# A change to a kernel

A Trainium2 kernel in raw Bass. Each change is traced through the code before it is run; then its result is given, and at the end why.

## The inputs

From the reference program:

~~~python
D_MODEL = 1024
BATCH = 1
SEQ = 256
DEPTH = 1
DEC_BATCH = 8
DEC_SEQ = 1
PAST_LEN = 2048
PAGE_SIZE = 128
N_META = 16
D_MIX = 2 * D_MODEL
D_SSM = D_MIX // 2
D_CONF = D_MIX - D_SSM
SSD_HEAD_DIM = 64
SSD_HEADS = D_SSM // SSD_HEAD_DIM
SSD_GROUPS = 2
SSD_STATE = 128
SSD_CONV = 4
SSD_CONV_DIM = D_SSM + 2 * SSD_GROUPS * SSD_STATE
CHUNK = 128
CONF_WIDTH = 31
N_EXPERTS = 32
TOP_K = 4
D_FF = D_MODEL
SWIGLU_LIMIT = 7.0
SWIGLU_ALPHA = 1.702
MOE_BLOCK = 128
EPS = 1e-5
D_IN_PROJ = D_SSM + SSD_CONV_DIM + SSD_HEADS + 2 * D_CONF
kernel_name = 'hymba_ssd_conformer_moe_step'
F32 = jnp.float32
~~~

The reference program's inputs, by name, type and shape:

~~~text
x_prompt: float32 [1, 256, 1024]
x_sample: float32 [8, 1, 1024]
state_ssm: float32 [1, 8, 16, 64, 128]
state_ssd_conv: float32 [1, 8, 3, 1536]
state_conf_conv: float32 [1, 8, 30, 1024]
meta_tokens: float32 [16, 1024]
g_mix: float32 [1, 1024]
w_in: float32 [1, 1024, 4624]
conv_ssd_w: float32 [1, 4, 1536]
conv_ssd_b: float32 [1, 1536]
dt_bias: float32 [1, 16]
a_log: float32 [1, 16]
d_skip: float32 [1, 16]
g_ssd_norm: float32 [1, 1024]
conv_conf_w: float32 [1, 31, 1024]
conv_conf_b: float32 [1, 1024]
ln_conf_g: float32 [1, 1024]
ln_conf_b: float32 [1, 1024]
w_out: float32 [1, 2048, 1024]
g_ffn: float32 [1, 1024]
w_router: float32 [1, 1024, 32]
b_router: float32 [1, 32]
w_gate: float32 [1, 32, 1024, 1024]
b_gate: float32 [1, 32, 1024]
w_up: float32 [1, 32, 1024, 1024]
b_up: float32 [1, 32, 1024]
w_down: float32 [1, 32, 1024, 1024]
b_down: float32 [1, 32, 1024]
g_final: float32 [1024]
~~~

## The kernel

This version passes the check below. Parts that the changes do not touch are left out, as marked.

~~~python
from contextlib import ExitStack
import concourse.bass as bass
from concourse import mybir
from concourse.alu_op_type import AluOpType as ALU
F32 = mybir.dt.float32
I32 = mybir.dt.int32
U32 = mybir.dt.uint32
ACT = mybir.ActivationFunctionType
AX = mybir.AxisListType.X
P = 128
D = 1024
KT = D // P
META, SEQ, NB = 16, 256, 8
TP = META + SEQ
T = TP + NB
TN = SEQ + NB
HEADS, HD, NST, GROUPS = 16, 64, 128, 2
HPG = HEADS // GROUPS
XBC = D + 2 * GROUPS * NST
XT_ = XBC // P
CW, SW = 31, 4
NE, TOPK = 32, 4
CAP = 128
HALF = 64
OVER = (TN * TOPK) // (CAP + 1)
EPS = 1e-5
LIMIT, ALPHA = 7.0, 1.702
FAR = 4096.0
COL_Z, COL_X, COL_DT, COL_VAL, COL_GATE = 0, D, D + XBC, D + XBC + HEADS, 2 * D + XBC + HEADS
X_TILE, Z_TILE, TILES = 2 * KT, 2 * KT + XT_, 3 * KT + XT_
NCH = TILES // 4
TILE_COLS = ([c + P * m for m in range(KT) for c in (COL_VAL, COL_GATE)] + [COL_X + P * m for m in range(XT_)]
             + [COL_Z + P * m for m in range(KT)])
VEC_PARTS = (("gmx", KT), ("gxb", XT_), ("gsn", KT), ("gcb", KT), ("glg", KT), ("glb", KT), ("gff", KT), ("gxw", SW * XT_),
             ("cw", KT * CW), ("wdt", KT * HEADS), ("wr", KT * NE), ("brt", NE), ("dtb", HEADS), ("aneg", HEADS), ("dsk", KT))
VEC_AT, VECS = {}, 0
# ... lines 37 to 39 left out
def build(nc, I, O):
    ctx = ExitStack()
    with ctx:
        def sb(name, n, dt=F32):
            return ctx.enter_context(nc.sbuf_tensor(name, [P, n], dt))
        def sem(name):
            return ctx.enter_context(nc.semaphore(name))
        def view(t, off, *dims):
            n = 1
            for d in dims:
                n *= d
            a = t[:, off:off + n]
            if len(dims) == 1:
                return a
            names = "abc"[:len(dims)]
            return a.rearrange("p (" + " ".join(names) + ") -> p " + " ".join(names),
                               **dict(zip(names, dims)))
        def flat(ap):
            names = " ".join("abcd"[:len(ap.shape) - 1])
            return ap.rearrange(f"p {names} -> p ({names})")
        def bc(ap, axis, n):
            a = ap.unsqueeze(axis)
            s = list(a.shape)
            s[axis] = n
            return a.to_broadcast(s)
        PIECE = 2 * D
        NP = 12
        ring = sb("ring", NP * PIECE)
        extra = sb("extra", 4 * PIECE)
        acts = sb("acts", 16400)
        small = sb("small", 4000)
        ps = ctx.enter_context(nc.psum_tensor("ps", [P, 8, 512], F32))
        PAD = CW - 1 - META
        uT = view(acts, 0, KT, T)
# ... lines 74 to 94 left out
        NST_IN = 4
        state = [view(ring, 8192 + D * s, HEADS, HD) for s in range(NST_IN)]
        so = [0]
        def sm(*dims):
            n = 1
            for d in dims:
                n *= d
            v = view(small, so[0], *dims)
            so[0] += n
            return v
        ident, tri, tri_s, ones, mean_w = sm(P), sm(P), sm(P), sm(P), sm(P)
        vecs = sm(VECS)
        def vec(name, *dims):
            a = vecs[:, VEC_AT[name][0]:VEC_AT[name][1]]
            if not dims:
                return a
            names = "ab"[:len(dims)]
            return a.rearrange("p (" + " ".join(names) + ") -> p " + " ".join(names), **dict(zip(names, dims)))
        gmx, gxb, gsn, gcb, glg, glb, gff = (vec(n) for n in ("gmx", "gxb", "gsn", "gcb", "glg", "glb", "gff"))
        xw, cw = vec("gxw", SW, XT_), vec("cw", KT, CW)
        wdt, wr = vec("wdt", KT, HEADS), vec("wr", KT, NE)
        brt, dtb, aneg, dsk = vec("brt"), vec("dtb"), vec("aneg"), vec("dsk")
        dtt, dta, dtw, dte, dtd = sm(4, HEADS), sm(4, HEADS), sm(4, HEADS), sm(4, HEADS), sm(4, HEADS)
        acum = sm(2, HEADS)
        dec, cdec = sm(HEADS), sm(HEADS)
        sgt = sm(2, T)
        stat = sm(4, 4)
        sdt = sm(KT, NB)
        xsmp, xsprod = sm(XT_, NB, SW), sm(XT_, NB, SW)
        xtail = sm(XT_, SW - 1 + NB)
        decd, decb = sm(NB, HEADS), sm(NB, HEADS)
        rstd3 = sm(TN)
        eps_c = sm(1)
        assert so[0] <= 4000, so[0]
        xrstd = sgt[:, 1, :]
        rstd = sgt[:, 0, :][:, 0:TN]
        rstd2 = sgt[:, 1, :][:, 0:TN]
        ge, sig = view(extra, 0, D), view(extra, 1024, D)
        ue, hdn = view(extra, 2048, D), view(extra, 3072, D)
        xg, ys = view(extra, 4096, D), view(extra, 5120, D)
        xT, hT_e = view(extra, 6144, D), view(extra, 7168, D)
        brow = view(acts, 0, D)
        oh = view(acts, D, HALF)
        pick = view(acts, D + HALF, NE + 2)
        slot_id = view(acts, D + HALF + NE + 2, 2)
        SG = view(acts, D + 256, TN)
        S = view(acts, 9872, 3, CAP)
        xn = view(acts, 10928, 3, D)
        m0 = 3072
        Pm = view(acts, m0, 2, TN)
        gp = view(acts, m0 + 2 * TN, TN)
        iota_f = view(acts, m0 + 1816, P)
        c0 = 5312
        slotp, gates = view(acts, c0, 3, NE + 2), view(acts, c0 + 102, 3, NE + 2)
        logit, top8 = view(acts, c0 + 204, 3, NE), view(acts, c0 + 300, 3, 8)
        topf, topw = view(acts, c0 + 324, 3, TOPK), view(acts, c0 + 336, 3, TOPK)
        eq, mask = view(acts, c0 + 348, TOPK, NE), view(acts, c0 + 476, 3, NE)
        tmp96 = view(acts, c0 + 572, 3, NE)
        cntf, nbo, cum = view(acts, c0 + 668, NE), view(acts, c0 + 700, NE), view(acts, c0 + 732, NE)
        ole, oe, ob = view(acts, c0 + 764, OVER, NE), view(acts, c0 + 1020, OVER + 1), view(acts, c0 + 1029, OVER)
        oslot = view(acts, c0 + 1037, 3)
        topi = view(acts, c0 + 1040, 3, 8).bitcast(U32)
        otab = view(acts, c0 + 1064, OVER + 1).bitcast(I32)
        zero32 = view(acts, c0 + 1073, NE)
        cnti = view(acts, c0 + 1111, NE + 2).bitcast(I32)
        rsum, nmax = view(acts, c0 + 1105, 3), view(acts, c0 + 1108, 3)
        hout = view(acts, 0, 3, D)
        gfin = view(acts, 7792, D)
        hsq = view(acts, 7792 + 1024, D)
        names = ("consts x_lo x_hi vec_loaded sq_a sq_v stat_mm xr_ready uT_ready win_done gsig_ready glu_done csmp_loaded xsmp_loaded "
                 "dt_mm dt_v dt_exp dt_ready ctap_ready conv_done xtap_ready xtail_out xconv_done xs_pre xa_ready z_out "
                 "acum_mm meta_v meta_exp decb_ready xtok_mm xdt_ready cb_mm acb_mm d_ready e_ready ce_ready m_ready xdec_ready "
# ... lines 167 to 170 left out
                 "rows_zeroed rows_loaded ys_zeroed late_loaded xg_done sg_tr pick_done gp_ready sc_done gate_done g_ready hdn_ready "
                 "y_back p_ready acc_done s_ready sig_ready gate_used piece_used o_tab f_ready f_out f_rd iota_ready").split()
        ev = {n: sem(n) for n in names}
        landed = [sem(f"pair_landed{i}") for i in range(NP // 2)]
        win_landed = [sem(f"win_landed{i}") for i in range(5)]
        st_in = [sem(f"state_landed{s}") for s in range(NST_IN)]
        sh_out = [sem(f"state_out{s}") for s in range(NST_IN)]
        block = ctx.enter_context(nc.Block())
        WIN_BUF = (0, 1, 2, 3, 4, 0, 1, 2, 3)
        WIN_PLACE = ((extra, 0), (extra, 4096), (ring, 16384), (ring, 20480), (ring, 12288))
        def win(c):
            t, o = WIN_PLACE[WIN_BUF[c]]
            return view(t, o, KT, 512)
        def win_row(c):
            t, o = WIN_PLACE[WIN_BUF[c]]
            return view(t, o, KT * 512)
        def tile_bank(j):
            return 3 * (j % 2) if j >= Z_TILE else j % 6
        def wout(q):
            return view(ring if q < 4 else extra, (16384 if q < 4 else 0) + (q % 4) * PIECE, 2, D)
        def wout_row(q):
            return view(ring if q < 4 else extra, (16384 if q < 4 else 0) + (q % 4) * PIECE, PIECE)
        def piece(p):
            return view(ring, p * PIECE, 2, D)
        def pair_row(q):
            return view(ring, 2 * q * PIECE, 2 * PIECE)
        expert_w = I["w_experts"]
        def expert_pair(e, q):
            return expert_w[bass.ds(e, 1), q].rearrange("o p n -> p (o n)")
        tok = [(0, P), (P, P), (2 * P, NB)]
        NR = CW - 1
        CONV_SETS = ((0, 1), (2, 3), (4, 5, 6, 7))
        ROUNDS = NR * len(CONV_SETS)
        UNIT_R = ((71, 72, 74, 75), (75, 76, 78, 79), (79, 80, 82, 83), (83, 84, 86, 87))
        UNIT_Z = (2, 4, 5, 7, 8)
        @block.sync
        def _(sp):
            for h, e_ in enumerate(("x_lo", "x_hi")):
                sp.dma_start(flat(xT_in[:, 4 * h:4 * h + 4, :]), I["x_cm"][:, 4 * T * h:4 * T * (h + 1)]).then_inc(ev[e_], 16)
            def load_win(c):
                sp.dma_start(win_row(c), I["w_in_t"][c]).then_inc(win_landed[WIN_BUF[c]], 16)
            def load_wout(q, landed_):
                sp.dma_start(wout_row(q), I["w_out_t"][q]).then_inc(landed_, 16)
            def prefetch(q):
                sp.dma_start(pair_row(q), expert_pair(0, q)).then_inc(landed[q], 16)
            def load_state(b):
                sp.dma_start(flat(state[b % NST_IN]), I["state_t"][b]).then_inc(st_in[b % NST_IN], 16)
# ... lines 218 to 261 left out
            sp.wait_ge(ev["wo_mm"], KT)
            prefetch(4)
            prefetch(5)
            sp.wait_ge(ev["rows_zeroed"], 1)
            sp.dma_start(brow[64:64 + NE, :], I["b_gate"]).then_inc(ev["rows_loaded"], 16)
            sp.dma_start(brow[96:96 + NE, :], I["b_up"]).then_inc(ev["rows_loaded"], 16)
            sp.wait_ge(ev["ys_zeroed"], 1)
            for h in range(2):
                sp.dma_start(ys[HALF * h:HALF * h + NE, 0:512], I["b_down"][:, 512 * h:512 * (h + 1)]
                             ).then_inc(ev["y_back"], 16)
            sp.dma_start(gfin, I["g_final"].partition_broadcast(P)).then_inc(ev["late_loaded"], 16)
            with sp.Fori(0, NE - 1) as i:
                sp.wait_ge(ev["gate_used"], i + 1)
                for q in range(2):
                    sp.dma_start(pair_row(q), expert_pair(i + 1, q)).then_inc(landed[q], 16)
                for q in range(2, NP // 2):
                    sp.wait_ge(ev["piece_used"], i * 8 + 2 * q - 2)
                    sp.dma_start(pair_row(q), expert_pair(i + 1, q)).then_inc(landed[q], 16)
            sp.wait_ge(ev["o_tab"], 1)
            n_over = sp.value_load(otab[0:1, OVER:OVER + 1], min_val=0, max_val=OVER)
            with sp.Fori(0, OVER) as j:
                with sp.If(j < n_over):
                    e = sp.value_load(otab[0:1, bass.ds(j, 1)], min_val=0, max_val=NE - 1)
                    sp.wait_ge(ev["piece_used"], j * 8 + NE * 8)
                    for q in range(NP // 2):
                        sp.dma_start(pair_row(q), expert_pair(e, q)).then_inc(landed[q], 16)
# ... lines 288 to 295 left out
        def _(g):
# ... lines 297 to 304 left out
            nc.gpsimd.memset(stat, 1.0)
            nc.gpsimd.memset(eps_c, EPS)
            nc.gpsimd.memset(cbuf[:, :, 0:PAD], 0.0).then_inc(ev["consts"], 1)
            g.wait_ge(ev["kept_out"], 64)
            g.wait_ge(ev["conv_done"], 1)
            nc.gpsimd.iota(iota_f, [[1, P]], base=0, channel_multiplier=0,
                           allow_small_or_imprecise_dtypes=True).then_inc(ev["iota_ready"], 1)
            g.wait_ge(ev["wo_used"], 1)
            nc.gpsimd.memset(ys[:, 0:512], 0.0).then_inc(ev["ys_zeroed"], 1)
            g.wait_ge(ev["yvar_mm"], 1)
            g.drain()
            nc.gpsimd.iota(slot_id, [[HALF, 2]], base=0, channel_multiplier=1, allow_small_or_imprecise_dtypes=True)
# ... lines 317 to 324 left out
        def _(a):
# ... lines 326 to 336 left out
            def gate_out(m):
                a.wait_ge(ev["win_done"], 2 * m + 2)
                if m >= 2:
                    a.wait_ge(ev["glu_done"], m - 1)
                act(sgt[:, m % 2, :], ps[:, tile_bank(2 * m + 1), 0:T], ACT.Sigmoid).then_inc(ev["gsig_ready"], 1)
            def first_wide_tap(m):
                a.wait_ge(ev["glu_done"], m + 1)
                act(conv[:, m, 0:SEQ], cbuf[:, m, 0:SEQ], ACT.Identity, scale=cw[:, m, 0:1], bias=gcb[:, m:m + 1]
                    ).then_inc(ev["ctap_ready"], 1)
# ... lines 346 to 362 left out
            def narrow_first(x):
                b_ = tile_bank(X_TILE + x)
                a.wait_ge(ev["win_done"], X_TILE + x + 1)
                act(xtail[:, x, :], ps[:, b_, TP - (SW - 1):T], ACT.Copy)
                if x == 0:
                    a.wait_ge(ev["xsmp_loaded"], 16)
                act(xsmp[:, x, :, SW - 1], ps[:, b_, TP:T], ACT.Copy).then_inc(ev["xtail_out"], 1)
                act(xa[:, x, 0:TP], ps[:, b_, 0:TP], ACT.Identity, scale=xw[:, SW - 1, x:x + 1], bias=gxb[:, x:x + 1]
                    ).then_inc(ev["xtap_ready"], 1)
            def narrow_silu(x):
                a.wait_ge(ev["xconv_done"], x + 1)
                act(xa[:, x, 0:TP], xa[:, x, 0:TP], ACT.Silu).then_inc(ev["xa_ready"], 1)
# ... lines 375 to 386 left out
            def z_tiles(first, last):
                for z in range(first, last):
                    a.wait_ge(ev["win_done"], Z_TILE + z + 1)
                    act(zT[:, z, :], ps[:, tile_bank(Z_TILE + z), 0:TN], ACT.Silu).then_inc(ev["z_out"], 1)
# ... lines 391 to 433 left out
            for j, (c, r) in enumerate(tok):
                act(xn[0:r, j, :], ps[0:r, 2 * j:2 * j + 2, :].rearrange("p a b -> p (a b)"), ACT.Copy,
                    scale=stat[0:r, 1, j:j + 1]).then_inc(ev["xn_ready"], 1)
            a.wait_ge(ev["nm_ready"], 1)
            for j, (c, r) in enumerate(tok):
                act(topw[0:r, j, :], top8[0:r, j, 0:TOPK], ACT.Exp, bias=nmax[0:r, j:j + 1],
                    accum_out=rsum[0:r, j:j + 1])
                a.drain()
            act(stat[:, 3, 0:3], stat[:, 0, 0:3], ACT.Copy).then_inc(ev["topexp"], 1)
            def inputs_out(i2):
                for b in range(2):
                    a.wait_ge(ev["xg_done"], i2 + 1 + b)
                    act(xg[:, 512 * b:512 * (b + 1)], ps[:, 4 + b, :], ACT.Copy).then_inc(ev["xg_out"], 1)
            def sigmoid(i2):
                for b in range(2):
                    a.wait_ge(ev["g_ready"], i2 + 1 + b)
                    act(sig[:, 512 * b:512 * (b + 1)], ge[:, 512 * b:512 * (b + 1)], ACT.Sigmoid, scale=ALPHA
                        ).then_inc(ev["sig_ready"], 1)
            def hidden_out(i2):
                for b in range(2):
                    a.wait_ge(ev["ht_done"], i2 + 1 + b)
                    act(hT_e[:, 512 * b:512 * (b + 1)], ps[:, b, :], ACT.Copy).then_inc(ev["ht_ready"], 1)
            def output_out(n):
                a.wait_ge(ev["piece_used"], n * 8 + 8)
                for b in range(2):
                    act(ys[:, 512 * b:512 * (b + 1)], ps[:, 4 + b, :], ACT.Copy).then_inc(ev["y_back"], 1)
            def gates_out(n):
                a.wait_ge(ev["pick_done"], n + 1)
                act(gp, ps[:, 7, 0:TN], ACT.Copy).then_inc(ev["gp_ready"], 1)
            inputs_out(0)
            with a.Fori(0, NE) as i:
                sigmoid(i * 2)
                gates_out(i)
                inputs_out(i * 2 + 2)
                hidden_out(i * 2)
                output_out(i)
            a.wait_ge(ev["o_tab"], 1)
            n_over = a.value_load(otab[0:1, OVER:OVER + 1], min_val=0, max_val=OVER)
            with a.Fori(0, OVER) as j:
                with a.If(j < n_over):
                    inputs_out(j * 2 + 2 * (NE + 1))
                    sigmoid(j * 2 + 2 * NE)
                    gates_out(j + NE)
                    hidden_out(j * 2 + 2 * NE)
                    output_out(j + NE)
            for j, (c, r) in enumerate(tok):
                a.wait_ge(ev["h_tr"], j + 4)
# ... lines 481 to 487 left out
        def _(v):
            V = nc.vector
            TT, TS, STT = V.tensor_tensor, V.tensor_scalar, V.scalar_tensor_tensor
# ... lines 491 to 499 left out
            def wide_conv(first, last):
                for q in range(first, last):
                    tiles, k = CONV_SETS[q // NR], 1 + q % NR
                    if k == 1:
                        v.wait_ge(ev["ctap_ready"], tiles[-1] + 1)
                    for m in tiles:
                        STT(conv[:, m, 0:SEQ], cbuf[:, m, k:k + SEQ], cw[:, m, k:k + 1], conv[:, m, 0:SEQ], ALU.mult, ALU.add)
                    v.drain()
            def glu(m):
                if m == 0:
                    v.wait_ge(ev["csmp_loaded"], 16)
                    v.wait_ge(ev["consts"], 1)
                v.wait_ge(ev["gsig_ready"], m + 1)
                val = ps[:, tile_bank(2 * m), :]
                TT(cbuf[:, m, PAD:PAD + TP], val[:, 0:TP], sgt[:, m % 2, 0:TP], ALU.mult)
                TT(csmp[:, m, :, CW - 1], val[:, TP:T], sgt[:, m % 2, TP:T], ALU.mult).then_inc(ev["glu_done"], 1)
# ... lines 516 to 605 left out
            def rows_of_chunk(n, r, g_):
                v.wait_ge(ev["xtok_mm"], n + 1)
                for h in range(2):
                    TT(xdt[0:r, 8 * h:8 * h + 8, :], ps[0:r, 1 + h, :].rearrange("p (h d) -> p h d", h=HPG),
                       bc(dtt[0:r, g_, 8 * h:8 * h + 8], 2, HD), ALU.mult)
                V.tensor_copy(flat(btok[0:r]), ps[0:r, 7, 0:256]).then_inc(ev["xdt_ready"], 1)
# ... lines 612 to 661 left out
            def decode(b):
                s = state[b % NST_IN]
                v.wait_ge(st_in[b % NST_IN], 16 * (b // NST_IN + 1))
                TT(s, s, bc(decb[:, b, :], 2, HD), ALU.mult)
                v.drain()
                v.wait_ge(ev["sbc_mm"], b + 1)
                for g_ in range(GROUPS):
                    half = flat(s[:, 8 * g_:8 * g_ + 8, :])
                    h = STT(half, ps[:, 3 + 2 * (b % 2) + g_, :], xa[:, KT + g_, TP + b:TP + b + 1], half, ALU.mult, ALU.add)
                h.then_inc(ev["sh_new"], 1)
# ... lines 672 to 755 left out
            def choose_slots(col):
                for j, (c, r) in enumerate(tok):
                    h = TS(S[0:r, j, :], iota_f[0:r, :], slotp[0:r, j, bass.ds(col, 1)], None, ALU.is_equal)
                return h
            def choose_bias(col):
                return V.tensor_copy(oh, pick[:, bass.ds(col, 1)].to_broadcast([P, HALF]))
# ... lines 762 to 789 left out
            def take_inputs(i2):
                for b in range(2):
                    v.wait_ge(ev["xt_done"], i2 + 1 + b)
                    TT(xT[:, 512 * b:512 * (b + 1)].rearrange("p (c h s) -> p c h s", c=4, h=2),
                       ps[:, 2 + b, :].rearrange("p (c h s) -> p c h s", c=4, h=2),
                       bc(gff.rearrange("p (h c) -> p c h", h=2), 3, HALF), ALU.mult).then_inc(ev["xt_ready"], 1)
            def add_back(n):
                for m in range(4):
                    v.wait_ge(ev["sc_done"], n + m + 1)
                    both = accT.rearrange("p (h m) t -> p m h t", h=2)[:, m]
                    TT(both, ps[:, 6:8, 0:TN], both, ALU.add).then_inc(ev["acc_done"], 1)
            def gate_in(n):
                for b in range(2):
                    v.wait_ge(ev[("gate_done", "gate_used")[b]], n + 1)
                    TS(ge[:, 512 * b:512 * (b + 1)], ps[:, b, :], LIMIT, None, ALU.min).then_inc(ev["g_ready"], 1)
            def hidden(n, i2):
                v.wait_ge(ev["piece_used"], n * 8 + 4)
                for b in range(2):
                    u, g_ = ue[:, 512 * b:512 * (b + 1)], ge[:, 512 * b:512 * (b + 1)]
                    TS(u, ps[:, 2 + b, :], LIMIT, -LIMIT, ALU.min, ALU.max)
                    v.drain()
                    STT(u, u, 1.0, g_, ALU.add, ALU.mult)
                    v.drain()
                    v.wait_ge(ev["sig_ready"], i2 + 1 + b)
                    TT(hdn[:, 512 * b:512 * (b + 1)], u, sig[:, 512 * b:512 * (b + 1)], ALU.mult
                       ).then_inc(ev["hdn_ready"], 1)
# ... lines 816 to 822 left out
            with v.Fori(0, NE) as i:
                add_back(i * 4)
                gate_in(i)
                v.wait_ge(ev["xg_done"], i * 2 + 2)
                choose_slots(i + 2).then_inc(ev["s_ready"], 1)
                v.wait_ge(ev["gp_ready"], i + 1)
                for b in range(2):
                    h = STT(Pm[:, b, :], ps[:, 6, 0:TN], slot_id[:, b:b + 1], gp, ALU.is_equal, ALU.mult)
                h.then_inc(ev["p_ready"], 1)
                choose_bias(i + 2).then_inc(ev["oh_ready"], 1)
                hidden(i, i * 2)
                take_inputs(i * 2 + 2)
            add_back(NE * 4)
            n_over = v.value_load(otab[0:1, OVER:OVER + 1], min_val=0, max_val=OVER)
# ... lines 837 to 871 left out
        def _(pe):
            MM = nc.tensor.matmul
            def TR(out, in_):
                r = in_.shape[0]
                return nc.tensor.transpose(out, in_, ident[0:r, 0:r])
# ... lines 877 to 914 left out
            def chunk_rows(n, c, r):
                pe.wait_ge(ev["xa_ready"], XT_)
                if n:
                    pe.wait_ge(ev["xdt_ready"], n)
                if n:
                    pe.wait_ge(ev["hT_ready"], 3 if n == 1 else 5)
                for m in range(KT):
                    TR(ps[0:r, 1 + m // 4, P * (m % 4):P * (m % 4 + 1)], xa[:, m, c:c + r])
                for g_ in range(GROUPS):
                    h = TR(ps[0:r, 7, P * g_:P * (g_ + 1)], xa[:, KT + g_, c:c + r])
                h.then_inc(ev["xtok_mm"], 1)
# ... lines 926 to 964 left out
            def spread(b):
                if b >= 2:
                    pe.wait_ge(ev["sh_new"], b - 1)
                for g_ in range(GROUPS):
                    h = MM(ps[:, 3 + 2 * (b % 2) + g_, :], ident[0:NB, b:b + 1].to_broadcast([NB, P]),
                           dtx[0:NB, 8 * g_:8 * g_ + 8, :].rearrange("p h d -> p (h d)"), start=True, stop=True)
                h.then_inc(ev["sbc_mm"], 1)
            def sample_y(b):
                pe.wait_ge(ev["sh_new"], b + 1)
                for m in range(KT):
                    h = MM(ps[:, 7, NB * m + b:NB * m + b + 1], state[b % NST_IN][:, 2 * m:2 * m + 2, :].rearrange("p h d -> p (h d)"),
                           xa[:, KT + 2 + m // 4, TP + b:TP + b + 1], start=True, stop=True)
                h.then_inc(ev["sh_y"], 1)
            def conf_tiles(first, last):
                for m in range(first, last):
                    for k in range(KT):
                        if m == 0:
                            pe.wait_ge(ev["conf_ready"], k + 1)
                        h = MM(ps[:, m, 0:TN], wout(4 + k // 2)[:, k % 2, P * m:P * (m + 1)], conv[:, k, :],
                               start=(k == 0), stop=False, skip_group_check=True)
                return h
# ... lines 986 to 1019 left out
            conf_tiles(6, 8).then_inc(ev["wo_used"], 1)
# ... lines 1021 to 1046 left out
            def halves(bank):
                return [ps[HALF * h:HALF * (h + 1), bank, :] for h in range(2)]
            def gather(n):
                for b in range(n):
                    for j, (c, r) in enumerate(tok):
                        for h_, dst in enumerate(halves(4 + b)):
                            h = MM(dst, S[0:r, j, HALF * b:HALF * (b + 1)], xn[0:r, j, 512 * h_:512 * (h_ + 1)],
                                   start=(j == 0), stop=(j == 2))
                    h.then_inc(ev["xg_done"], 3 - n)
            def turn(n, src, bank, done):
                for b in range(n):
                    for c in range(4):
                        h = TR(ps[:, bank + b, P * c:P * (c + 1)], src[:, 512 * b + P * c:512 * b + P * (c + 1)])
                    h.then_inc(done, 3 - n)
            def bias(bank, row):
                for h_, dst in enumerate(halves(bank)):
                    MM(dst, oh[row:row + NE, :], brow[row:row + NE, 512 * h_:512 * (h_ + 1)],
                       start=True, stop=False, skip_group_check=True)
            def piece_products(p, b, src, bank, fresh, i16):
                pe.wait_ge(landed[p // 2], i16)
                hs = []
                for k in range(2):
                    kk = 2 * (p % 4) + k
                    o = 512 * b + P * (kk % 4) + HALF * (kk // 4)
                    for h_, dst in enumerate(halves(bank + b)):
                        hs.append(MM(dst, src[:, o:o + HALF], piece(p)[:, k, 512 * h_:512 * (h_ + 1)],
                                     start=(fresh and kk == 0), stop=(kk == KT - 1), skip_group_check=True))
                return hs[0], hs[-1]
            def scatter(n, m, n4):
                if m:
                    pe.wait_ge(ev["acc_done"], n4 + m)
                for b in range(n):
                    for h_ in range(2):
                        rows = slice(HALF * h_, HALF * (h_ + 1))
                        h = MM(ps[:, 6 + h_, 0:TN], ys[rows, 512 * b + P * m:512 * b + P * (m + 1)], Pm[rows, b, :],
                               start=(b == 0), stop=(b == n - 1))
                h.then_inc(ev["sc_done"], 1)
            def pick_slots():
                for row in (0, NE):
                    for h_, dst in enumerate(halves(6 + row // NE)):
                        h = MM(dst[:, 0:TN], oh[row:row + NE, :], SG[row:row + NE, :], start=True, stop=True)
                h.then_inc(ev["pick_done"], 1)
            def by_width(count, what):
                with pe.If(count < HALF + 1):
                    what(1)
                with pe.Else():
                    what(2)
            def count_of(i):
                return pe.value_load(cnti[0:1, bass.ds(i, 1)], min_val=0, max_val=TN)
# ... lines 1096 to 1105 left out
            h.then_inc(ev["sg_tr"], 1)
            pe.wait_ge(ev["xg_out"], 2)
            by_width(first, lambda n: turn(n, xg, 2, ev["xt_done"]))
            pe.wait_ge(ev["rows_loaded"], 32)
            def gate_of(n, i16, then):
                for p in range(4):
                    _, h = piece_products(p, 0, xT, 0, False, i16)
                    if p == 3:
                        h.then_inc(ev["gate_done"], 1)
                    then(n, p)
            def up_of(n, i16, n4):
                if n == 2:
                    bias(1, 64)
                    bias(3, 96)
                    for p in range(4):
                        _, h = piece_products(p, 1, xT, 0, False, i16)
                    h.then_inc(ev["gate_used"], 1)
                for p in range(4, 8):
                    for b in range(n):
                        h0, h = piece_products(p, b, xT, 2, False, i16)
                        if n == 1 and p == 4:
                            h0.then_inc(ev["gate_used"], 1)
                    h.then_inc(ev["piece_used"], 1)
                    if p == 5:
                        pe.wait_ge(ev["acc_done"], n4 + 4)
                        pick_slots()
            def turn_hidden(n, i2):
                for b in range(n):
                    pe.wait_ge(ev["hdn_ready"], i2 + 1 + b)
                    for c in range(4):
                        h = TR(ps[:, b, P * c:P * (c + 1)], hdn[:, 512 * b + P * c:512 * b + P * (c + 1)])
                    h.then_inc(ev["ht_done"], 3 - n)
            def down_of(n, i2, i16):
                for p in range(8, NP):
                    for b in range(n):
                        if p == 8:
                            pe.wait_ge(ev["ht_ready"], i2 + 1 + b)
                        _, h = piece_products(p, b, hT_e, 4, True, i16)
                    h.then_inc(ev["piece_used"], 1)
            with pe.Fori(0, NE) as i:
                former, count, following = count_of(i), count_of(i + 1), count_of(i + 2)
                pe.wait_ge(ev["oh_ready"], i + 1)
                pe.wait_ge(ev["xt_ready"], i * 2 + 2)
                bias(0, 64)
                bias(2, 96)
                def former_rows(n, p):
                    if p == 0:
                        pe.wait_ge(ev["p_ready"], i + 1)
                        pe.wait_ge(ev["y_back"], i * 2 + 32)
                    scatter(n, p, i * 4)
                by_width(former, lambda n: gate_of(n, i * 16 + 16, former_rows))
                by_width(count, lambda n: up_of(n, i * 16 + 16, i * 4))
                pe.wait_ge(ev["s_ready"], i + 2)
                by_width(following, lambda n: gather(n))
                by_width(count, lambda n: turn_hidden(n, i * 2))
                pe.wait_ge(ev["xg_out"], i * 2 + 4)
                def turn_following(n):
                    if n == 2:
                        pe.wait_ge(ev["hdn_ready"], i * 2 + 2)
                    turn(n, xg, 2, ev["xt_done"])
                by_width(following, turn_following)
                by_width(count, lambda n: down_of(n, i * 2, i * 16 + 16))
                pe.wait_ge(ev["ht_ready"], i * 2 + 2)
            pe.wait_ge(ev["p_ready"], NE + 1)
            pe.wait_ge(ev["y_back"], NE * 2 + 32)
            def last_rows(n):
                for m in range(4):
                    scatter(n, m, NE * 4)
# ... lines 1174 to 1176 left out
            with pe.Fori(0, OVER) as j:
                with pe.If(j < n_over):
                    pe.wait_ge(ev["s_ready"], j + NE + 2)
                    gather(2)
                    pe.wait_ge(ev["xg_out"], j * 2 + 2 * (NE + 2))
                    turn(2, xg, 2, ev["xt_done"])
                    pe.wait_ge(ev["xt_ready"], j * 2 + 2 * (NE + 2))
                    bias(0, 64)
                    bias(2, 96)
                    gate_of(2, j * 16 + 16 * (NE + 1), lambda n, p: None)
                    pe.wait_ge(ev["acc_done"], j * 4 + 4 * (NE + 1))
                    up_of(2, j * 16 + 16 * (NE + 1), j * 4 + 4 * NE)
                    turn_hidden(2, j * 2 + 2 * NE)
                    down_of(2, j * 2 + 2 * NE, j * 16 + 16 * (NE + 1))
                    pe.wait_ge(ev["p_ready"], j + NE + 2)
                    pe.wait_ge(ev["y_back"], j * 2 + NE * 2 + 34)
                    for m in range(4):
# ... lines 1194 to 1199 left out
_INS = ["x_cm", "vecs", "w_in_t", "w_out_t", "csmp_in", "xsmp_in", "state_t", "b_gate", "b_up", "b_down", "g_final", "w_experts"]
_OUTS = {"y_p": (1, SEQ, D), "y_s": (NB, 1, D), "ssm_p_t": (P, D), "ssd_p_t": (P, XT_ * (SW - 1 + NB)),
         "conf_p_t": (P, KT, CW - 1), "ssm_s_t": (NB, P, D), "ssd_s_t": (P, XT_ * NB * SW), "conf_s_t": (P, KT * NB * CW)}
def _channels(a):
    a = a.reshape(a.shape[:-1] + (a.shape[-1] // P, P))
    return a.transpose((a.ndim - 1, a.ndim - 2) + tuple(range(a.ndim - 2)))
def kernel(**inputs):
# ... lines 1207 to 1234 left out
    for name in _INS:
        a = _np.ascontiguousarray(laid[name])
        arrays[f"in_{name}"] = a
        ins[name] = nc.dram_tensor(f"in_{name}", a.shape, _mybir.dt.from_np(a.dtype), kind="ExternalInput").ap()
    for name, shape in _OUTS.items():
        outs[name] = nc.dram_tensor(f"out_{name}", shape, F32, kind="ExternalOutput").ap()
# ... lines 1241 to 1252 left out
~~~

## The check

Each version is built for the chip and then run in the instruction-level simulator with its race detector on. The run must end, and the outputs must be finite and agree with the reference within bounds. A version can fail by a data race, a semaphore race, a deadlock, NaN or inf, wrong values, a read of memory that it has not written, or a refusal by the build. The simulator fills memory that was never written with NaN and refuses most reads of bytes that still belong to an earlier tile.

## Change 1, to the kernel above

~~~diff
--- before.py
+++ after.py
@@ -63,11 +63,11 @@
             s[axis] = n
             return a.to_broadcast(s)
         PIECE = 2 * D
-        NP = 12
-        ring = sb("ring", NP * PIECE)
+        NP, SLOTS = 12, 16
+        main = sb("main", NP * PIECE + 16400)
+        ring, acts = main, main[:, NP * PIECE:NP * PIECE + 16400]
         extra = sb("extra", 4 * PIECE)
-        acts = sb("acts", 16400)
-        small = sb("small", 4000)
+        small = sb("small", 4040)
         ps = ctx.enter_context(nc.psum_tensor("ps", [P, 8, 512], F32))
         PAD = CW - 1 - META
         uT = view(acts, 0, KT, T)
@@ -114,18 +114,18 @@
         xw, cw = vec("gxw", SW, XT_), vec("cw", KT, CW)
         wdt, wr = vec("wdt", KT, HEADS), vec("wr", KT, NE)
         brt, dtb, aneg, dsk = vec("brt"), vec("dtb"), vec("aneg"), vec("dsk")
+        stat, eps_c = sm(4, 4), sm(1)
+        route = so[0]
         dtt, dta, dtw, dte, dtd = sm(4, HEADS), sm(4, HEADS), sm(4, HEADS), sm(4, HEADS), sm(4, HEADS)
         acum = sm(2, HEADS)
         dec, cdec = sm(HEADS), sm(HEADS)
         sgt = sm(2, T)
-        stat = sm(4, 4)
         sdt = sm(KT, NB)
         xsmp, xsprod = sm(XT_, NB, SW), sm(XT_, NB, SW)
         xtail = sm(XT_, SW - 1 + NB)
         decd, decb = sm(NB, HEADS), sm(NB, HEADS)
         rstd3 = sm(TN)
-        eps_c = sm(1)
-        assert so[0] <= 4000, so[0]
+        assert so[0] <= 4040 and route + 1150 + D <= 4040, so[0]
         xrstd = sgt[:, 1, :]
         rstd = sgt[:, 0, :][:, 0:TN]
         rstd2 = sgt[:, 1, :][:, 0:TN]
@@ -133,34 +133,30 @@
         ue, hdn = view(extra, 2048, D), view(extra, 3072, D)
         xg, ys = view(extra, 4096, D), view(extra, 5120, D)
         xT, hT_e = view(extra, 6144, D), view(extra, 7168, D)
-        brow = view(acts, 0, D)
-        oh = view(acts, D, HALF)
-        pick = view(acts, D + HALF, NE + 2)
-        slot_id = view(acts, D + HALF + NE + 2, 2)
-        SG = view(acts, D + 256, TN)
-        S = view(acts, 9872, 3, CAP)
+        brow = view(acts, 8192, D)
+        Pm, gp = view(acts, 9216, 2, TN), view(acts, 9744, TN)
+        SG = view(acts, 10008, TN)
+        S = view(acts, 10272, 3, CAP)
+        oh, pick, slot_id = view(acts, 10656, HALF), view(acts, 10720, NE + 2), view(acts, 10754, 2)
+        iota_f = view(acts, 10756, P)
         xn = view(acts, 10928, 3, D)
-        m0 = 3072
-        Pm = view(acts, m0, 2, TN)
-        gp = view(acts, m0 + 2 * TN, TN)
-        iota_f = view(acts, m0 + 1816, P)
-        c0 = 5312
-        slotp, gates = view(acts, c0, 3, NE + 2), view(acts, c0 + 102, 3, NE + 2)
-        logit, top8 = view(acts, c0 + 204, 3, NE), view(acts, c0 + 300, 3, 8)
-        topf, topw = view(acts, c0 + 324, 3, TOPK), view(acts, c0 + 336, 3, TOPK)
-        eq, mask = view(acts, c0 + 348, TOPK, NE), view(acts, c0 + 476, 3, NE)
-        tmp96 = view(acts, c0 + 572, 3, NE)
-        cntf, nbo, cum = view(acts, c0 + 668, NE), view(acts, c0 + 700, NE), view(acts, c0 + 732, NE)
-        ole, oe, ob = view(acts, c0 + 764, OVER, NE), view(acts, c0 + 1020, OVER + 1), view(acts, c0 + 1029, OVER)
-        oslot = view(acts, c0 + 1037, 3)
-        topi = view(acts, c0 + 1040, 3, 8).bitcast(U32)
-        otab = view(acts, c0 + 1064, OVER + 1).bitcast(I32)
-        zero32 = view(acts, c0 + 1073, NE)
-        cnti = view(acts, c0 + 1111, NE + 2).bitcast(I32)
-        rsum, nmax = view(acts, c0 + 1105, 3), view(acts, c0 + 1108, 3)
-        hout = view(acts, 0, 3, D)
-        gfin = view(acts, 7792, D)
-        hsq = view(acts, 7792 + 1024, D)
+        c0 = route
+        slotp, gates = view(small, c0, 3, NE + 2), view(small, c0 + 102, 3, NE + 2)
+        logit, top8 = view(small, c0 + 204, 3, NE), view(small, c0 + 300, 3, 8)
+        topf, topw = view(small, c0 + 324, 3, TOPK), view(small, c0 + 336, 3, TOPK)
+        eq, mask = view(small, c0 + 348, TOPK, NE), view(small, c0 + 476, 3, NE)
+        tmp96 = view(small, c0 + 572, 3, NE)
+        cntf, nbo, cum = view(small, c0 + 668, NE), view(small, c0 + 700, NE), view(small, c0 + 732, NE)
+        ole, oe, ob = view(small, c0 + 764, OVER, NE), view(small, c0 + 1020, OVER + 1), view(small, c0 + 1029, OVER)
+        oslot = view(small, c0 + 1037, 3)
+        topi = view(small, c0 + 1040, 3, 8).bitcast(U32)
+        otab = view(small, c0 + 1064, OVER + 1).bitcast(I32)
+        zero32 = view(small, c0 + 1073, NE)
+        cnti = view(small, c0 + 1111, NE + 2).bitcast(I32)
+        rsum, nmax = view(small, c0 + 1105, 3), view(small, c0 + 1108, 3)
+        gfin = view(small, c0 + 1150, D)
+        hout = view(main, 0, 3, D)
+        hsq = view(extra, 0, D)
         names = ("consts x_lo x_hi vec_loaded sq_a sq_v stat_mm xr_ready uT_ready win_done gsig_ready glu_done csmp_loaded xsmp_loaded "
                  "dt_mm dt_v dt_exp dt_ready ctap_ready conv_done xtap_ready xtail_out xconv_done xs_pre xa_ready z_out "
                  "acum_mm meta_v meta_exp decb_ready xtok_mm xdt_ready cb_mm acb_mm d_ready e_ready ce_ready m_ready xdec_ready "
@@ -171,7 +167,7 @@
                  "rows_zeroed rows_loaded ys_zeroed late_loaded xg_done sg_tr pick_done gp_ready sc_done gate_done g_ready hdn_ready "
                  "y_back p_ready acc_done s_ready sig_ready gate_used piece_used o_tab f_ready f_out f_rd iota_ready").split()
         ev = {n: sem(n) for n in names}
-        landed = [sem(f"pair_landed{i}") for i in range(NP // 2)]
+        landed = [sem(f"pair_landed{i}") for i in range(SLOTS // 2)]
         win_landed = [sem(f"win_landed{i}") for i in range(5)]
         st_in = [sem(f"state_landed{s}") for s in range(NST_IN)]
         sh_out = [sem(f"state_out{s}") for s in range(NST_IN)]
@@ -190,10 +186,12 @@
             return view(ring if q < 4 else extra, (16384 if q < 4 else 0) + (q % 4) * PIECE, 2, D)
         def wout_row(q):
             return view(ring if q < 4 else extra, (16384 if q < 4 else 0) + (q % 4) * PIECE, PIECE)
-        def piece(p):
-            return view(ring, p * PIECE, 2, D)
-        def pair_row(q):
-            return view(ring, 2 * q * PIECE, 2 * PIECE)
+        def slot_of(s, p):
+            return (NP * s + p) % SLOTS
+        def piece(slot):
+            return view(main, slot * PIECE, 2, D)
+        def pair_row(pair):
+            return view(main, 2 * pair * PIECE, 2 * PIECE)
         expert_w = I["w_experts"]
         def expert_pair(e, q):
             return expert_w[bass.ds(e, 1), q].rearrange("o p n -> p (o n)")
@@ -262,6 +260,9 @@
             sp.wait_ge(ev["wo_mm"], KT)
             prefetch(4)
             prefetch(5)
+            sp.wait_ge(ev["yvar_mm"], 1)
+            for q in range(2):
+                sp.dma_start(pair_row(6 + q), expert_pair(1, q)).then_inc(landed[6 + q], 16)
             sp.wait_ge(ev["rows_zeroed"], 1)
             sp.dma_start(brow[64:64 + NE, :], I["b_gate"]).then_inc(ev["rows_loaded"], 16)
             sp.dma_start(brow[96:96 + NE, :], I["b_up"]).then_inc(ev["rows_loaded"], 16)
@@ -270,13 +271,24 @@
                 sp.dma_start(ys[HALF * h:HALF * h + NE, 0:512], I["b_down"][:, 512 * h:512 * (h + 1)]
                              ).then_inc(ev["y_back"], 16)
             sp.dma_start(gfin, I["g_final"].partition_broadcast(P)).then_inc(ev["late_loaded"], 16)
-            with sp.Fori(0, NE - 1) as i:
-                sp.wait_ge(ev["gate_used"], i + 1)
-                for q in range(2):
-                    sp.dma_start(pair_row(q), expert_pair(i + 1, q)).then_inc(landed[q], 16)
-                for q in range(2, NP // 2):
-                    sp.wait_ge(ev["piece_used"], i * 8 + 2 * q - 2)
-                    sp.dma_start(pair_row(q), expert_pair(i + 1, q)).then_inc(landed[q], 16)
+            def load_next(e, s, last=False):
+                for q in range(2, 6):
+                    if q < 4:
+                        sp.wait_ge(ev["gate_used"], e)
+                    else:
+                        sp.wait_ge(ev["piece_used"], e * 8 + (2 * q - 14))
+                    pair = slot_of(s, 2 * q) // 2
+                    sp.dma_start(pair_row(pair), expert_pair(e, q)).then_inc(landed[pair], 16)
+                if not last:
+                    for q in range(2):
+                        sp.wait_ge(ev["piece_used"], e * 8 + (2 * q - 2))
+                        pair = slot_of(s + 1, 2 * q) // 2
+                        sp.dma_start(pair_row(pair), expert_pair(e + 1, q)).then_inc(landed[pair], 16)
+            with sp.Fori(0, NE // 4 - 1) as ii:
+                for s in range(1, 5):
+                    load_next(ii * 4 + s, s)
+            for e in range(NE - 3, NE):
+                load_next(e, e % 4, e == NE - 1)
             sp.wait_ge(ev["o_tab"], 1)
             n_over = sp.value_load(otab[0:1, OVER:OVER + 1], min_val=0, max_val=OVER)
             with sp.Fori(0, OVER) as j:
@@ -440,19 +452,17 @@
                     accum_out=rsum[0:r, j:j + 1])
                 a.drain()
             act(stat[:, 3, 0:3], stat[:, 0, 0:3], ACT.Copy).then_inc(ev["topexp"], 1)
-            def inputs_out(i2):
-                for b in range(2):
-                    a.wait_ge(ev["xg_done"], i2 + 1 + b)
-                    act(xg[:, 512 * b:512 * (b + 1)], ps[:, 4 + b, :], ACT.Copy).then_inc(ev["xg_out"], 1)
+            def inputs_out(i2, b):
+                a.wait_ge(ev["xg_done"], i2 + 1 + b)
+                act(xg[:, 512 * b:512 * (b + 1)], ps[:, 4 + b, :], ACT.Copy).then_inc(ev["xg_out"], 1)
             def sigmoid(i2):
                 for b in range(2):
                     a.wait_ge(ev["g_ready"], i2 + 1 + b)
                     act(sig[:, 512 * b:512 * (b + 1)], ge[:, 512 * b:512 * (b + 1)], ACT.Sigmoid, scale=ALPHA
                         ).then_inc(ev["sig_ready"], 1)
-            def hidden_out(i2):
-                for b in range(2):
-                    a.wait_ge(ev["ht_done"], i2 + 1 + b)
-                    act(hT_e[:, 512 * b:512 * (b + 1)], ps[:, b, :], ACT.Copy).then_inc(ev["ht_ready"], 1)
+            def hidden_out(i2, b):
+                a.wait_ge(ev["ht_done"], i2 + 1 + b)
+                act(hT_e[:, 512 * b:512 * (b + 1)], ps[:, b, :], ACT.Copy).then_inc(ev["ht_ready"], 1)
             def output_out(n):
                 a.wait_ge(ev["piece_used"], n * 8 + 8)
                 for b in range(2):
@@ -460,21 +470,25 @@
             def gates_out(n):
                 a.wait_ge(ev["pick_done"], n + 1)
                 act(gp, ps[:, 7, 0:TN], ACT.Copy).then_inc(ev["gp_ready"], 1)
-            inputs_out(0)
+            inputs_out(0, 0)
+            inputs_out(0, 1)
             with a.Fori(0, NE) as i:
                 sigmoid(i * 2)
+                for b in range(2):
+                    inputs_out(i * 2 + 2, b)
+                    hidden_out(i * 2, b)
                 gates_out(i)
-                inputs_out(i * 2 + 2)
-                hidden_out(i * 2)
                 output_out(i)
             a.wait_ge(ev["o_tab"], 1)
             n_over = a.value_load(otab[0:1, OVER:OVER + 1], min_val=0, max_val=OVER)
             with a.Fori(0, OVER) as j:
                 with a.If(j < n_over):
-                    inputs_out(j * 2 + 2 * (NE + 1))
+                    inputs_out(j * 2 + 2 * (NE + 1), 0)
+                    inputs_out(j * 2 + 2 * (NE + 1), 1)
                     sigmoid(j * 2 + 2 * NE)
+                    hidden_out(j * 2 + 2 * NE, 0)
+                    hidden_out(j * 2 + 2 * NE, 1)
                     gates_out(j + NE)
-                    hidden_out(j * 2 + 2 * NE)
                     output_out(j + NE)
             for j, (c, r) in enumerate(tok):
                 a.wait_ge(ev["h_tr"], j + 4)
@@ -825,12 +839,12 @@
                 gate_in(i)
                 v.wait_ge(ev["xg_done"], i * 2 + 2)
                 choose_slots(i + 2).then_inc(ev["s_ready"], 1)
+                hidden(i, i * 2)
                 v.wait_ge(ev["gp_ready"], i + 1)
                 for b in range(2):
                     h = STT(Pm[:, b, :], ps[:, 6, 0:TN], slot_id[:, b:b + 1], gp, ALU.is_equal, ALU.mult)
                 h.then_inc(ev["p_ready"], 1)
                 choose_bias(i + 2).then_inc(ev["oh_ready"], 1)
-                hidden(i, i * 2)
                 take_inputs(i * 2 + 2)
             add_back(NE * 4)
             n_over = v.value_load(otab[0:1, OVER:OVER + 1], min_val=0, max_val=OVER)
@@ -1062,14 +1076,15 @@
                 for h_, dst in enumerate(halves(bank)):
                     MM(dst, oh[row:row + NE, :], brow[row:row + NE, 512 * h_:512 * (h_ + 1)],
                        start=True, stop=False, skip_group_check=True)
-            def piece_products(p, b, src, bank, fresh, i16):
-                pe.wait_ge(landed[p // 2], i16)
+            def piece_products(p, b, src, bank, fresh, s, i48):
+                slot = slot_of(s, p)
+                pe.wait_ge(landed[slot // 2], i48 + 16 * ((NP * s + p) // SLOTS + 1))
                 hs = []
                 for k in range(2):
                     kk = 2 * (p % 4) + k
                     o = 512 * b + P * (kk % 4) + HALF * (kk // 4)
                     for h_, dst in enumerate(halves(bank + b)):
-                        hs.append(MM(dst, src[:, o:o + HALF], piece(p)[:, k, 512 * h_:512 * (h_ + 1)],
+                        hs.append(MM(dst, src[:, o:o + HALF], piece(slot)[:, k, 512 * h_:512 * (h_ + 1)],
                                      start=(fresh and kk == 0), stop=(kk == KT - 1), skip_group_check=True))
                 return hs[0], hs[-1]
             def scatter(n, m, n4):
@@ -1107,45 +1122,45 @@
             pe.wait_ge(ev["xg_out"], 2)
             by_width(first, lambda n: turn(n, xg, 2, ev["xt_done"]))
             pe.wait_ge(ev["rows_loaded"], 32)
-            def gate_of(n, i16, then):
+            def gate_of(n, s, i48, then):
                 for p in range(4):
-                    _, h = piece_products(p, 0, xT, 0, False, i16)
+                    _, h = piece_products(p, 0, xT, 0, False, s, i48)
                     if p == 3:
                         h.then_inc(ev["gate_done"], 1)
                     then(n, p)
-            def up_of(n, i16, n4):
+            def up_of(n, s, i48):
                 if n == 2:
                     bias(1, 64)
                     bias(3, 96)
                     for p in range(4):
-                        _, h = piece_products(p, 1, xT, 0, False, i16)
+                        _, h = piece_products(p, 1, xT, 0, False, s, i48)
                     h.then_inc(ev["gate_used"], 1)
                 for p in range(4, 8):
                     for b in range(n):
-                        h0, h = piece_products(p, b, xT, 2, False, i16)
+                        h0, h = piece_products(p, b, xT, 2, False, s, i48)
                         if n == 1 and p == 4:
                             h0.then_inc(ev["gate_used"], 1)
                     h.then_inc(ev["piece_used"], 1)
-                    if p == 5:
-                        pe.wait_ge(ev["acc_done"], n4 + 4)
-                        pick_slots()
             def turn_hidden(n, i2):
                 for b in range(n):
                     pe.wait_ge(ev["hdn_ready"], i2 + 1 + b)
                     for c in range(4):
                         h = TR(ps[:, b, P * c:P * (c + 1)], hdn[:, 512 * b + P * c:512 * b + P * (c + 1)])
                     h.then_inc(ev["ht_done"], 3 - n)
-            def down_of(n, i2, i16):
+            def down_of(n, i2, s, i48):
                 for p in range(8, NP):
                     for b in range(n):
                         if p == 8:
                             pe.wait_ge(ev["ht_ready"], i2 + 1 + b)
-                        _, h = piece_products(p, b, hT_e, 4, True, i16)
+                            pe.wait_ge(ev["xg_out"], i2 + 3 + b)
+                        _, h = piece_products(p, b, hT_e, 4, True, s, i48)
                     h.then_inc(ev["piece_used"], 1)
-            with pe.Fori(0, NE) as i:
+            def expert(i, s, i48):
                 former, count, following = count_of(i), count_of(i + 1), count_of(i + 2)
                 pe.wait_ge(ev["oh_ready"], i + 1)
                 pe.wait_ge(ev["xt_ready"], i * 2 + 2)
+                if s:
+                    pe.wait_ge(ev["ht_ready"], i * 2)
                 bias(0, 64)
                 bias(2, 96)
                 def former_rows(n, p):
@@ -1153,19 +1168,25 @@
                         pe.wait_ge(ev["p_ready"], i + 1)
                         pe.wait_ge(ev["y_back"], i * 2 + 32)
                     scatter(n, p, i * 4)
-                by_width(former, lambda n: gate_of(n, i * 16 + 16, former_rows))
-                by_width(count, lambda n: up_of(n, i * 16 + 16, i * 4))
+                def turn_following(n):
+                    for b in range(n):
+                        pe.wait_ge(ev["xg_out"], i * 2 + 3 + b)
+                        if b:
+                            pe.wait_ge(ev["hdn_ready"], i * 2 + 2)
+                    turn(n, xg, 2, ev["xt_done"])
+                by_width(former, lambda n: gate_of(n, s, i48, former_rows))
+                by_width(count, lambda n: up_of(n, s, i48))
                 pe.wait_ge(ev["s_ready"], i + 2)
-                by_width(following, lambda n: gather(n))
+                by_width(following, gather)
                 by_width(count, lambda n: turn_hidden(n, i * 2))
-                pe.wait_ge(ev["xg_out"], i * 2 + 4)
-                def turn_following(n):
-                    if n == 2:
-                        pe.wait_ge(ev["hdn_ready"], i * 2 + 2)
-                    turn(n, xg, 2, ev["xt_done"])
+                pe.wait_ge(ev["acc_done"], i * 4 + 4)
+                pick_slots()
                 by_width(following, turn_following)
-                by_width(count, lambda n: down_of(n, i * 2, i * 16 + 16))
-                pe.wait_ge(ev["ht_ready"], i * 2 + 2)
+                by_width(count, lambda n: down_of(n, i * 2, s, i48))
+            with pe.Fori(0, NE // 4) as ii:
+                for s in range(4):
+                    expert(ii * 4 + s, s, ii * 48)
+                pe.wait_ge(ev["ht_ready"], ii * 8 + 8)
             pe.wait_ge(ev["p_ready"], NE + 1)
             pe.wait_ge(ev["y_back"], NE * 2 + 32)
             def last_rows(n):
@@ -1183,11 +1204,12 @@
                     pe.wait_ge(ev["xt_ready"], j * 2 + 2 * (NE + 2))
                     bias(0, 64)
                     bias(2, 96)
-                    gate_of(2, j * 16 + 16 * (NE + 1), lambda n, p: None)
+                    gate_of(2, 0, j * 16 + 24 * 16, lambda n, p: None)
+                    up_of(2, 0, j * 16 + 24 * 16)
+                    turn_hidden(2, j * 2 + 2 * NE)
                     pe.wait_ge(ev["acc_done"], j * 4 + 4 * (NE + 1))
-                    up_of(2, j * 16 + 16 * (NE + 1), j * 4 + 4 * NE)
-                    turn_hidden(2, j * 2 + 2 * NE)
-                    down_of(2, j * 2 + 2 * NE, j * 16 + 16 * (NE + 1))
+                    pick_slots()
+                    down_of(2, j * 2 + 2 * NE, 0, j * 16 + 24 * 16)
                     pe.wait_ge(ev["p_ready"], j + NE + 2)
                     pe.wait_ge(ev["y_back"], j * 2 + NE * 2 + 34)
                     for m in range(4):
~~~

### Trace

1. Hunks in order.
 - Buffers: `ring` and `acts` become one tensor `main`; `SLOTS = 16`; `small` is 4040 wide.
 - `stat, eps_c` move before `route`; the routing tables and `gfin` go to `small` from `route`; the asserts change.
 - `brow, Pm, gp, SG, S, oh, pick, slot_id, iota_f` go to `acts` 8192–10884; `hout` to `main` 0; `hsq` to `extra` 0.
 - `landed` has 8 entries; `slot_of`, `piece` and `pair_row` use 16 slots.
 - SP: two early loads of expert 1, then `load_next`.
 - ACT: `inputs_out`/`hidden_out` take `b` and interleave; `gates_out` is later.
 - DVE: `hidden` moves ahead of the `gp_ready` wait.
 - PE: slot and count arithmetic, `pick_slots` after `turn_hidden`, a four-expert body, the overflow order.

2. Space. `main` is 24576 + 16400 = 40976 words, 163904 bytes; `extra` 32768; `small` 16160. The total is 212832 bytes. The SBUF account in the Trainium skill leaves 224 − 16, about 208 KiB. It fits, with hardly anything to spare. Sixteen slots end at 32768, which is `acts` column 8192, where `brow` starts.

3. `small`. VECS sums to 812 from `VEC_PARTS`; five constant tiles give 640; `stat` and `eps_c` give 17; `route` = 1469. Tables end at 1469 + 1144 = 2613, `gfin` is 2619–3643, below 4040. `so[0]` ends at 3897. `gfin` overlaps `xsmp`, `xsprod`, `xtail`, `decd`, `decb` and the first 10 columns of `rstd3` (3633–3897). The load comes after `wo_mm` KT and the `ys_zeroed` wait, and gpsimd waits `kept_out` 64 before `ys_zeroed`. The last reader of `rstd3` is left out, so this stays open.

4. Does a load overwrite a live slot? Piece p of expert e has index 12e + p, and its predecessor is 16 earlier. For q = 2, 3 these are pieces 0–3 of e−1, closed by `gate_used, e`. For q = 4 they are pieces 4, 5, and `e * 8 + (2 * q - 14)` = 8(e−1) + 2. For q = 5 the wait is 8(e−1) + 4. The next expert's q = 0 takes pieces 8, 9 under 8e − 2, and q = 1 pieces 10, 11 under 8e. Each matches the `piece_used` increments.

5. Do the load counts agree? Four experts use 24 pairs over 8 semaphores, 3 loads or 48 each: `ii * 48`. Expert 1 piece 4 has index 16: slot 0, wait 16·2 = 32, the second load of pair 0. Expert 3 piece 11 is index 47: slot 15, wait 48. The Fori covers e = 1..28, then 29..31, the last without a successor. All pairs end at 384, and overflow waits 400, since `24 * 16` + 16. Only one load is in flight per semaphore because each reload follows PE consumption.

6. Deadlock in a middle trip, i = 5? PE runs `gate_of` and `up_of`, then waits `s_ready` 7. DVE raises that after `gate_in` and `xg_done` 12, which the previous gather gave. DVE then runs `hidden`, needing `piece_used` 44 and `sig_ready`; ACT's `sigmoid` comes first in its trip. PE gathers and turns hidden rows. ACT takes xg half 0, hT half 0, xg half 1, hT half 1; all were issued by PE without waiting on later ACT work. `pick_slots` follows `acc_done` 24, already raised by `add_back`. `gp_ready`, `p_ready`, `oh_ready` and `xt_done` follow. The cycle is broken.

7. PSUM in that trip. `turn_hidden` writes banks 0 and 1 after `hdn_ready`, which follows `gate_in`. `turn_following` writes bank 3 only after `hdn_ready` i2+2. `down_of` writes 4 + b only after `xg_out` i2+3+b. The next `bias(0, 64)` is guarded by `ht_ready` i·2 for s > 0 and by the loop tail for s = 0. `pick_slots` uses banks 6 and 7 after `acc_done`. With width 1 each group increments by 2 and ACT's second half reads a bank that PE does not write.

8. The overflow body now needs `hdn_ready` before `pick_slots`. DVE's overflow order is left out and unchanged by the diff. With about 33 rows per expert on average against `CAP` 128, entry into that branch looks unlikely.

9. Early loads into slots 12–15 (`acts` 0–8191) wait `wo_mm` KT and `yvar_mm`. Most of the tensors there before are in omitted lines. A residual read after the last product would matter, but no printed line shows one there.

10. `iota_f` is the one moved tile written early. Its lines are unchanged: `g.wait_ge(ev["kept_out"], 64)`, `g.wait_ge(ev["conv_done"], 1)`, then `nc.gpsimd.iota(iota_f, ...)`. Only afterwards come `wo_used` and `yvar_mm`. The other small tiles beside it, such as `slot_id`, are written after `yvar_mm`. So which phase-one buffer holds `acts` 10756–10884?

11. Printed shapes give uT 2240, cbuf 8·286 = 2288, csmp 8·8·31 = 1984, conv 2112, zT 2112, xa 12·280 = 3360, and xT_in 2240, inferred from its loads. They total 16336 of 16400. Above 10928 lie 5472 = 3360 + 2112 columns, which fits xa plus a 2112-wide buffer. The old `hsq` start, 8816, is 10928 − 2112. With uT, cbuf and csmp first (6512) and xT_in next, 8816 is reached within 64 columns. This likely places conv or zT over 10756–10884, and the old `iota_f` at 4888 inside csmp, which explains its two waits. It is inference, as the views themselves are left out.

12. Under that layout, are conv and zT dead at `conv_done`? No. `conf_tiles` reads `conv[:, k, :]` until `wo_used`, which gpsimd waits for only after the iota. zT is the gate on the SSD output, whose natural reader lies before `yvar_mm`, also waited for only later. Columns 10756–10884 would be tokens 92–219 of one row of that buffer. The Trainium skill's overview states that engines are independent and unsynchronised access to the same memory is a hazard. No printed wait closes the access.

13. Weighing: the ring, counts, PSUM and engine order close. The open places are `iota_f` at 10756 with its old waits, the early slots 12–15, and the `gfin`/`rstd3` overlap. The first is met earliest and the size arithmetic supports it: a Pool write over conv or zT while PE or DVE still use it. The forecast is a data race, tempered by the unseen layout.

Verdict before the run: it fails with a data race (chance of passing: 42 in 100).

### Result

The version failed with a data race.

~~~text
RaceCondition: Single-core race (core 0)
READ(main) without proper synchronization with prior op WRITE(main) which is Pool instruction #17, but this READ is only synchronized with Pool instructions through #16.
Prior Instruction I-469 :  PL Iota wait:S[conv_done]>=1 out=[dt.float32@main_set+35332:[[40976, 128], [1, 128]]] pattern=[[1, 128]] base=0 channel_multiplier=0  update:S[iota_ready]++1
Current Instruction I-2468 :  PE Matmult out=[dt.float32@ps_set:[[4096, 128], [1, 264]]] in=[dt.float32@main_set+35240:[[40976, 128], [1, 264]], dt.float32@small_set+512:[[4040, 128], [1, 128]]] start_tensor_calc=False stop_tensor_calc=False tile_size=(128, 128) tile_position=(0, 0) 
~~~

## Trying a fix

Steps 10 to 12 found this. The Iota write at 35332 is 24576 + 10756; the PE read covers 35240 to 35503, row 3 of `conv`, which starts at `acts` 9872, against `mean_w` at `small` 512. `iota_f` needs 128 private columns, which `small` has after 3897.

~~~diff
--- before.py
+++ after.py
@@ -126,4 +126,5 @@
         decd, decb = sm(NB, HEADS), sm(NB, HEADS)
         rstd3 = sm(TN)
+        iota_f = sm(P)
         assert so[0] <= 4040 and route + 1150 + D <= 4040, so[0]
         xrstd = sgt[:, 1, :]
@@ -139,5 +140,4 @@
         S = view(acts, 10272, 3, CAP)
         oh, pick, slot_id = view(acts, 10656, HALF), view(acts, 10720, NE + 2), view(acts, 10754, 2)
-        iota_f = view(acts, 10756, P)
         xn = view(acts, 10928, 3, D)
         c0 = route
~~~

`iota_f` takes `small` columns 3897 to 4025, under the assert's 4040 and above `gfin`, which ends at 3643. No other printed view names those columns, so the early iota meets no reader and its old waits may stay. The SBUF total is unchanged. What remains is the early loads into slots 12–15, the overlap of `gfin` with the first 10 columns of `rstd3`, and the left-out writes of the other moved tables, any of which this race may have hidden. Chance of passing: 77 in 100.

The patched version passed the check.

The run confirms that `iota_f` in `small` columns 3897 to 4025 removes the reported race and that no other fault shows in the simulator; the patched version was not run on a chip. The patch cures the fault by separate storage, adds no wait and keeps the whole change. It spends 128 spare columns of `small`. The run does not prove that the overlap of `gfin` with 10 columns of `rstd3`, whose last reader is left out, is safe on a chip.

## Why change 1 failed

The rule is that a write onto columns which another engine still reads needs a semaphore wait that covers the last read; the Trainium skill's overview says that engines synchronise only through semaphores. Before the change the tile lay at `acts` 4888, likely inside `csmp`, which `kept_out` and `conv_done` protected. A chip could be harmed too: index values can stand in the row when the mean is taken.

The trace in hindsight. The forecast was right. Steps 10 to 12 decided it: the new address, the kept waits and the buffer inferred from sizes, conv or zT; row 3 of `conv` is the operand in the message.

Step 3's 2613 is the last column of `cnti`; counted as the range for `gfin` is, with the end left out, the tables end at 1469 + 1111 + 34 = 2614, still below 2619. Step 7's "a bank that PE does not write" is false when `count` is wide and `following` narrow: `down_of` then writes bank 5, closed by the `xg_out` wait.

Step 10's "one moved tile written early" is false: `stat` and `eps_c` move too, as step 1 says, and gpsimd fills them before `consts`; they keep columns of their own below `route`. For the other tiles that sentence, like step 11's layout, rested on left-out lines. Step 12 named `conf_tiles`; the reported reader is a product with `mean_w`.

The doubts over slots 12 to 15 and over `gfin` and `rstd3` remain in the patched version, in which the run reported no fault.

To carry over. When a change moves a scratch tile onto another buffer's columns, list that buffer's last reads and writes on every engine and check that the writer's waits cover them; waits kept from the old address may guard only the old occupant. Where free columns exist, a place of its own needs no such wait.
